# A change to a kernel

A Trainium2 kernel in raw Bass. Each change is traced through the code before it is run; then its result is given, and at the end why.

## The inputs

From the reference program:

~~~python
D_MODEL = 2048
BATCH = 1
SEQ = 1024
DEPTH = 1
DEC_BATCH = 8
DEC_SEQ = 8
PAST_LEN = 8192
PAGE_SIZE = 128
HEAD = 64
D_R = D_MODEL // 2
H_R = D_R // HEAD
R_W = 64
R_A = 64
D_SHIFT = 3 * D_R + R_W + R_A
CHUNK = 128
D_G = D_MODEL // 2
N_GROUPS = 8
GW = D_G // N_GROUPS
N_IN = D_SHIFT + D_R + 3 * D_G + 2 * D_MODEL
RMS_EPS = 1e-6
LN_EPS = 1e-5
GN_EPS = 64e-5
kernel_name = "rwkv7_chunk_sgu_gated_hybrid_step"
_drawn_inputs = setup_inputs
def setup_inputs(seed: int = 0) -> dict:
    key = jax.random.key(seed)
    ks = jax.random.split(key, 32)
    nrm = lambda k, shape, s: jax.random.normal(k, shape, jnp.float32) * s
    return {
        "x_prompt": nrm(ks[0], (BATCH, SEQ, D_MODEL), 1.0),
        "x_sample": nrm(ks[1], (DEC_BATCH, DEC_SEQ, D_MODEL), 1.0),
        "state_wkv": nrm(ks[2], (DEPTH, DEC_BATCH, H_R, HEAD, HEAD), 0.3),
        "state_shift": nrm(ks[3], (DEPTH, DEC_BATCH, 1, D_SHIFT), 1.0),
        "norm_g": 1.0 + nrm(ks[4], (DEPTH, D_MODEL), 0.05),
        "w_in": nrm(ks[5], (DEPTH, D_MODEL, N_IN), D_MODEL ** -0.5),
        "shift_mu": jax.random.uniform(ks[6], (DEPTH, D_SHIFT), jnp.float32, 0.1, 0.9),
        "w0": nrm(ks[7], (DEPTH, D_R), 0.5),
        "w2": nrm(ks[8], (DEPTH, R_W, D_R), 0.5 * R_W ** -0.5),
        "a0": nrm(ks[9], (DEPTH, D_R), 0.1),
        "a2": nrm(ks[10], (DEPTH, R_A, D_R), R_A ** -0.5),
        "k_k": 0.85 + nrm(ks[11], (DEPTH, D_R), 0.05),
        "k_a": 1.0 + nrm(ks[12], (DEPTH, D_R), 0.05),
        "r_k": nrm(ks[13], (DEPTH, H_R, HEAD), 0.1),
        "lnx_g": 1.0 + nrm(ks[14], (DEPTH, D_R), 0.05),
        "lnx_b": nrm(ks[15], (DEPTH, D_R), 0.02),
        "sgu_ln_g": 1.0 + nrm(ks[16], (DEPTH, D_G), 0.05),
        "sgu_ln_b": nrm(ks[17], (DEPTH, D_G), 0.02),
        "sgu_w": nrm(ks[18], (DEPTH, N_GROUPS, CHUNK, CHUNK), CHUNK ** -0.5),
        "sgu_b": 1.0 + nrm(ks[19], (DEPTH, N_GROUPS, CHUNK), 0.1),
        "w_proj_a": nrm(ks[20], (DEPTH, D_R, D_MODEL), D_R ** -0.5),
        "w_proj_b": nrm(ks[21], (DEPTH, D_G, D_MODEL), D_G ** -0.5),
        "w_out": nrm(ks[22], (DEPTH, D_MODEL, D_MODEL), D_MODEL ** -0.5),
        "final_norm_g": 1.0 + nrm(ks[23], (D_MODEL,), 0.05),
    }
def setup_inputs(seed=0):
    import zlib
    import numpy as np
    out = dict(_drawn_inputs(seed))
    spreads = {}
    factors = {'k_k': 4.522, 'lnx_g': 3.905, 'lnx_b': 8.0, 'sgu_ln_b': 2.882}
    for name, (base, spread) in spreads.items():
        noise = np.random.default_rng([zlib.crc32(name.encode()), seed]).standard_normal(out[name].shape)
        drawn = base * np.exp(spread * noise) if base else spread * noise
        out[name] = __import__('jax').numpy.asarray(drawn.astype(out[name].dtype))
    for name, factor in factors.items():
        out[name] = (out[name] * factor).astype(out[name].dtype)
    return out
~~~

## The kernel

This version passes the check below. Parts that the changes do not touch are left out, as marked.

~~~python
from contextlib import ExitStack
import concourse.bass as bass
from concourse import mybir
P = 128
D_MODEL, D_R, D_G = 2048, 1024, 1024
KT = D_MODEL // P
KH = D_R // P
HEAD = 64
PAIRS = D_R // P
PROMPT, BATCH, STEPS = 1024, 8, 8
SAMPLE = BATCH * STEPS
TOK = PROMPT + SAMPLE
NCH = 364
TP = 3 * NCH
ZO = 4
ZW = ZO + TP
PAD = TP - TOK
CH = 64
NCHUNK = PROMPT // CH
Q = 128
T_R, T_K, T_V, T_LR, T_GR = 0, 8, 16, 24, 25
T_U, T_VG, T_GG, T_GA, T_GB, NTILE = 33, 41, 49, 57, 73, 89
# ... lines 23 to 28 left out
MUL, ADD, SUB = ALU.mult, ALU.add, ALU.subtract
# ... lines 30 to 71 left out
    def sb(self, name, shape, dt=F32):
        return self.stack.enter_context(self.nc.sbuf_tensor(name, shape, dt))
    def ps(self, name, shape):
        return self.stack.enter_context(self.nc.psum_tensor(name, shape, F32))
    def sem(self, name):
        self.sems.append(self.nc.alloc_semaphore(name))
        return self.sems[-1]
# ... lines 79 to 83 left out
class Gemm:
    def __init__(self, nc, sc, tag, wt, kts, xh, xl, koff):
        self.nc, self.wt, self.kts, self.xh, self.xl, self.koff = nc, wt, kts, xh, xl, koff
# ... lines 87 to 106 left out
    def products(self, pe, i, s, before=lambda k: None):
        pe.wait_ge(self.lo_ready[s], i + 1)
        pe.wait_ge(self.evacuated[s], i)
        for k in range(self.kts):
# ... lines 111 to 113 left out
            for w, x in ((self.wh, self.xh), (self.wh, self.xl), (self.wl, self.xh)):
                for c in range(3):
                    mm = pe.matmul(self.acc[s][:, c, 0:NCH], w[s][:, k * P:(k + 1) * P],
                                   x[:, kx, c * NCH:(c + 1) * NCH],
                                   start=(k == 0 and w is self.wh and x is self.xh),
# ... lines 119 to 130 left out
def phase_in(nc, xT, norm_g, wt, z):
    with ExitStack() as stack:
        sc = Scope(nc, stack)
        xh = sc.sb("in_xh", [P, KT, TP], F32R)
        xl = sc.sb("in_xl", [P, KT, TP], F32R)
        gm = Gemm(nc, sc, "in", wt, KT, xh, xl, (0, 0))
        stage = [sc.sb(f"in_stage{s}", [P, ZW]) for s in range(2)]
        sqb = [b[:, ZO:ZW] for b in stage]
# ... lines 139 to 141 left out
        rstd = sc.sb("in_rstd", [P, TP])
        xr = [sc.sb(f"in_x{n}", [P, TP]) for n in range(2)]
        ring = [xr[0][:, :], xr[1][:, :], rstd[:, :], gm.raw[1][:, 0:TP]]
# ... lines 145 to 148 left out
        stored = [sc.sem(f"in_stored{s}") for s in range(2)]
        turns = NTILE // 2
        x = lambda n: ring[n % 4]
        with nc.Block() as block:
            @block.sync
            def _(sp):
                sp.dma_start(g_sb[:, :], norm_g).then_inc(g_loaded, 16)
                gm.load(sp, 0, 0, 0)
                for n in range(KT):
# ... lines 158 to 160 left out
                    sp.dma_start(x(n)[:, 0:TOK], xT[n]).then_inc(x_loaded[n % 4], 16)
# ... lines 162 to 170 left out
            def _(pool):
                pool.memset(ones[:, :], 1.0 / D_MODEL).then_inc(const_ready, 1)
                pool.memset(eps[:, :], RMS_EPS).then_inc(const_ready, 1)
                pool.memset(stage[0][:, 0:ZO], 0.0).then_inc(const_ready, 1)
                pool.memset(stage[1][:, 0:ZO], 0.0).then_inc(const_ready, 1)
                for b in ring:
                    pool.memset(b[:, TOK:TP], 0.0).then_inc(const_ready, 1)
            @block.scalar
            def _(act):
# ... lines 180 to 188 left out
                def store(g, i, s):
                    act.wait_ge(gm.evacuated[s], i + 1)
                    act.dma_start(tile_of(z, g), stage[s][:, :]).then_inc(stored[s], 16)
                in_slots(act, NTILE, store)
                act.wait_ge(stored[0], 16 * (NTILE - turns))
                act.wait_ge(stored[1], 16 * turns)
            @block.vector
            def _(dve):
# ... lines 197 to 199 left out
                for n in range(KT):
                    dve.wait_ge(x_loaded[n % 4], 16 * (n // 4 + 1))
                    dve.tensor_scalar(xh[:, n, :], x(n), g_sb[:, n:n + 1], None, MUL).then_inc(xh_ready, 1)
                    dve.wait_ge(xh_ready, n + 1)
                    dve.scalar_tensor_tensor(xl[:, n, :], x(n), g_sb[:, n:n + 1], xh[:, n, :].bitcast(F32), MUL,
# ... lines 205 to 209 left out
                def evacuate(i, s):
                    dve.wait_ge(gm.group_done[s], i + 1)
                    dve.wait_ge(stored[s], i * 16)
                    dve.tensor_tensor(pieces(stage[s][:, ZO:ZW]), gm.sums(s), pieces(rstd[:, :]),
                                      MUL).then_inc(gm.evacuated[s], 1)
# ... lines 215 to 244 left out
def phase_rwkv(nc, z, lowrank, lr_bias, mu, par, table, shiftT, stateT, yT, shift_out, swkv_out, pwkv_out):
    with ExitStack() as stack:
        sc = Scope(nc, stack)
        sb, sem = sc.sb, sc.sem
        H2 = slice(0, HEAD), slice(HEAD, P)
        FOUR = slice(0, 4), slice(4, 8)
# ... lines 251 to 262 left out
        kk, sq = big("kk"), big("sq")
# ... lines 264 to 298 left out
        xr = pl[2][:, :, :].rearrange("p u (j c) -> p u j c", j=2)
# ... lines 300 to 304 left out
        MM, LL, LT, EE, BB = (L0, L1, L2, L3), (L0, L2), (L1, L3), (E0, E1), (B0, B1)
# ... lines 306 to 310 left out
        lrmix_ready, lr_ready, wa_done, sig_ready = sem("lrmix_ready"), sem("lr_ready"), sem("wa_done"), sem("sig_ready")
# ... lines 312 to 319 left out
        gs_ready, gate_ready, wc_ready = sem("gs_ready"), sem("gate_ready"), sem("wc_ready")
# ... lines 321 to 347 left out
        def sync_load(sp, c):
            if is_sample(c):
                z_at, g_at = ZO + PROMPT - 1, ZO + PROMPT
            elif isinstance(c, int):
                z_at, g_at = c * CH + (ZO - 1), c * CH + ZO
            else:
                z_at, g_at = sp.snap(c * CH + (ZO - 1)), sp.snap(c * CH + ZO)
            cols = (lambda at, n: slice(at, at + n)) if isinstance(c, int) else bass.ds
            after(sp, mix_ready, c * 2)
            sp.dma_start(zin[:, :, :], z[0:N_SHIFT, :, cols(z_at, CH + 1)].rearrange("n p c -> p n c")
# ... lines 358 to 360 left out
            after(sp, gate_ready, c)
            sp.dma_start(gin[:, :, :], z[T_GR:T_GR + PAIRS, :, cols(g_at, CH)].rearrange("n p c -> p n c")
                         ).then_inc(gin_loaded, 16)
        def v_diff(dve, c):
# ... lines 365 to 379 left out
            dve.tensor_scalar(mix[:, T_LR, :], mix[:, T_LR, :], mu_sb[:, T_LR:T_LR + 1], None, MUL).then_inc(lrs_ready, 1)
            dve.wait_ge(lrs_ready, c + 1)
            dve.tensor_tensor(mix[:, T_LR, :], mix[:, T_LR, :], cur[:, T_LR, :], ADD).then_inc(lrmix_ready, 1)
        def p_scale(pool, c):
            pool.wait_ge(diff_ready, c + 1)
            pool.tensor_tensor(mix[:, 0:T_LR, :], mix[:, 0:T_LR, :],
                               mu_sb[:, 0:T_LR].unsqueeze(2).broadcast_to([P, T_LR, CH]), MUL).then_inc(scaled_ready, 1)
# ... lines 387 to 395 left out
        def t_lowrank(pe, c):
            pe.wait_ge(lr_ready, c * 2 + 2)
            after(pe, bkt_ready, c * 2)
            for f in range(2):
                for p in range(4 * f, 4 * f + 4):
                    out, cols = by(EE[f], 4)[:, p % 4, :], slice(p * P, (p + 1) * P)
                    pe.matmul(out, lrw[:, cols], lr[:, :, :].rearrange("p j c -> p (j c)"), start=True, stop=False)
                    mm = pe.matmul(out, lrb[:, cols], lr_one, start=False, stop=True)
                mm.then_inc(wa_done, 1)
        def a_sigmoids(act, c):
            for f in range(2):
                act.wait_ge(wa_done, c * 2 + f + 1)
                nc.scalar.activation(swa[:, :, FOUR[f], :].rearrange("p j u c -> p u j c"),
                                     bank[EE[f]][:, :].rearrange("p (u j c) -> p u j c", u=4, j=2),
                                     ACT.Sigmoid).then_inc(sig_ready, 1)
        def a_gate(act, c):
            act.wait_ge(gin_loaded, c * 16 + 16)
            nc.scalar.activation(gs[:, :, :], gin[:, :, :], ACT.Sigmoid).then_inc(gs_ready, 1)
        def v_scan(dve, c):
            dve.wait_ge(sig_ready, c * 2 + 2)
            dve.tensor_tensor_scan(flat(cum[:, :, :]), resets[is_sample(c)], flat(sw), 0.0, MUL, ADD).then_inc(cum_ready, 1)
        def v_k(dve, c):
            dve.scalar_tensor_tensor(k2[:, :, :], sa, -1.0, k_a, ADD, MUL).then_inc(t1_ready, 1)
            dve.wait_ge(t1_ready, c + 1)
            dve.scalar_tensor_tensor(k2[:, :, :], k2[:, :, :], 1.0, k, ADD, MUL).then_inc(k2_ready, 1)
        def p_early(pool, c):
            pool.wait_ge(mix_ready, c * 2 + 1)
            pool.tensor_tensor(kk[:, :, :], k, k_k, MUL).then_inc(kkr_ready, 1)
# ... lines 424 to 426 left out
            pool.tensor_tensor(rk[:, :, :], r, k2[:, :, :], MUL).then_inc(rk_ready, 1)
            pool.wait_ge(rk_ready, c + 1)
            pool.tensor_tensor(rk[:, :, :], rk[:, :, :], r_k, MUL).then_inc(rkp_ready, 1)
            pool.wait_ge(exp_ready, c * 3 + 2)
            pool.tensor_tensor(bk[:, :, 1, :], k2[:, :, :], en[:, :, :], MUL).then_inc(k_ready, 1)
        def a_exps(act, c):
            act.wait_ge(cum_ready, c + 1)
            nc.scalar.activation(ep[:, :, :], cum[:, :, :], ACT.Exp, scale=-DECAY).then_inc(exp_ready, 1)
            nc.scalar.activation(en[:, :, :], cum[:, :, :], ACT.Exp, scale=DECAY).then_inc(exp_ready, 1)
            act.wait_ge(cum1_ready, c + 1)
            nc.scalar.activation(em[:, :, :], cum1[:, :, :], ACT.Exp, scale=-DECAY).then_inc(exp_ready, 1)
        def a_square(act, c):
            act.wait_ge(kkr_ready, c + 1)
            nc.scalar.activation(sq[:, :, :], kk[:, :, :], ACT.Square).then_inc(sq_ready, 1)
        def t_sumsq(pe, c):
            pe.wait_ge(sq_ready, c + 1)
            pe.wait_ge(sig_ready, c * 2 + 1)
            for p in range(PAIRS):
                mm = pe.matmul(bank[E0][0:NH, 0:CH], hsum[:, p, :], sq[:, p, :], start=(p == 0), stop=(p == PAIRS - 1))
# ... lines 446 to 449 left out
        def v_norm(dve, c):
# ... lines 451 to 455 left out
            dve.tensor_tensor(rnx[:, :, :], rn[:, :].unsqueeze(1).broadcast_to([NH, PAIRS, CH]),
                              of_pair.unsqueeze(2).broadcast_to([NH, PAIRS, CH]), MUL).then_inc(rnx_ready, 1)
        def t_spread_norm(pe, c):
            pe.wait_ge(rnx_ready, c + 1)
            pe.wait_ge(sig_ready, c * 2 + 2)
# ... lines 461 to 465 left out
        def v_kk(dve, c):
            dve.wait_ge(rnb_done, c + 1)
            dve.tensor_tensor(kk[:, :, :], kk[:, :, :], by(E1, PAIRS), MUL).then_inc(kk_ready, 1)
            dve.wait_ge(kk_ready, c + 1)
            dve.tensor_tensor(bsa[:, :, :], kk[:, :, :], sa, MUL).then_inc(bsa_ready, 1)
        def v_ar(dve, c, h):
# ... lines 472 to 474 left out
            dve.scalar_tensor_tensor(a[H2[h], :, h, 0, :], kk[H2[h], :, :], -1.0, em[H2[h], :, :],
                                     MUL, MUL).then_inc(ar_ready, 1)
            dve.tensor_tensor(a[H2[h], :, h, 1, :], r[H2[h], :, :], ep[H2[h], :, :], MUL).then_inc(ar_ready, 1)
        def v_b(dve, c):
            dve.wait_ge(bonus_done, c + 1)
            after(dve, bonus_ready, c)
            dve.tensor_tensor(bv[:, :, :], by(E0, PAIRS), v, MUL).then_inc(bv_ready, 1)
            dve.wait_ge(bsa_ready, c + 1)
            after(dve, bkw_ready, c * 2)
            dve.tensor_tensor(bk[:, :, 0, :], bsa[:, :, :], en[:, :, :], MUL).then_inc(b_ready, 1)
# ... lines 485 to 508 left out
        def v_mask(dve, c):
            msk = masks[is_sample(c)].unsqueeze(1).broadcast_to([P, 4, P])
            after(dve, u_done, c * 2 - 2)
            for q in range(4):
                dve.wait_ge(m_done, c * 4 + q + 1)
                dve.tensor_tensor(pb(m, c)[:, 2 * q:2 * q + 2, :, :, :].rearrange("p u h j c -> p (u h) (j c)"),
                                  by(MM[q], 4), msk, MUL).then_inc(m_ready, 1)
# ... lines 516 to 520 left out
        def p_mid(pool, c):
# ... lines 522 to 524 left out
            for j in range(2):
                if is_sample(c):
                    split = lambda ap: ap.rearrange("p u (b t) -> p u b t", t=STEPS)
                    pool.tensor_tensor(split(bkw[:, :, j, :]), split(bk[:, :, j, :]),
                                       split(ep[:, :, :])[:, :, :, STEPS - 1:STEPS].broadcast_to(
                                           [P, PAIRS, BATCH, STEPS]), MUL).then_inc(bkw_ready, 1)
                else:
                    pool.tensor_tensor(bkw[:, :, j, :], bk[:, :, j, :], ep[:, :, CH - 1:CH].broadcast_to([P, PAIRS, CH]),
                                       MUL).then_inc(bkw_ready, 1)
            pool.wait_ge(gs_ready, c + 1)
            after(pool, yo_ready, c - 1)
            pool.tensor_tensor(pb(gate, c)[:, :, :], gs[:, :, :], gin[:, :, :], MUL).then_inc(gate_ready, 1)
# ... lines 537 to 554 left out
        def v_tt(dve, c):
            dve.wait_ge(at_ready, c * 2 + 2)
            dve.tensor_tensor(pb(tt, c)[:, :, :], at[:, :, :], diag2[:, :].unsqueeze(1).broadcast_to([P, PAIRS, P]),
                              MUL).then_inc(tt_ready, 1)
# ... lines 559 to 591 left out
        def v_level(dve, c, n):
# ... lines 593 to 595 left out
            for f in range(2):
                dve.wait_ge(lp_done, (c * NL + n) * 2 + f + 1)
                dve.tensor_tensor(halves_of(pl[n][:, FOUR[f], :], b)[0], halves_of(by(LL[f], 4), b)[0],
                                  lmask[n][:, :].rearrange("p (n b) -> p n b", b=b), MUL).then_inc(lp_ready, 1)
            for f in range(2):
                if not last:
                    dst = halves_of(t[:, FOUR[f], :], b)[0]
                    dve.wait_ge(lt_done, (c * (NL - 1) + n) * 2 + f + 1)
                    dve.tensor_tensor(dst, dst, halves_of(by(LL[f], 4), b)[0], ADD).then_inc(lt_ready, 1)
                dst = halves_of(pb(tt, c)[:, FOUR[f], :], b)[1]
                dve.wait_ge(ltt_done, (c * NL + n) * 2 + f + 1)
                dve.tensor_tensor(dst, dst, halves_of(by(LT[f], 4), b)[1], ADD).then_inc(ltt_ready, 1)
        def t_rhs(pe, c):
# ... lines 609 to 611 left out
            for f in range(2):
                if sample:
                    pe.wait_ge(xr_ready, f + 1)
                for p in range(4 * f, 4 * f + 4):
                    for h in range(2):
                        out = by(BB[f], 4)[H2[0], p % 4, H2[h]]
                        if sample:
                            pe.matmul(out, xr[:, p, 0, :], ident[:, H2[h]], start=True, stop=False)
# ... lines 620 to 666 left out
        def v_decay(dve, c, b=0):
# ... lines 668 to 671 left out
            dve.tensor_tensor(stw[:, :, :], src, pb(wc, c)[:, :, at_b:at_b + 1].broadcast_to([P, PAIRS, HEAD]),
                              MUL).then_inc(stw_ready, 1)
        def v_state(dve, c):
            for b in range(BATCH if is_sample(c) else 1):
                dst = sts[:, b, :, :] if is_sample(c) else st[:, :, :]
# ... lines 677 to 680 left out
                for f in range(2):
                    dve.wait_ge(s_done, (c + b) * 2 + f + 1)
                    for h in range(2):
                        dve.tensor_tensor(dst[H2[h], FOUR[f], :], stw[H2[h], FOUR[f], :],
# ... lines 685 to 707 left out
        def a_sd(act, c):
            act.wait_ge(var_done, c + 1)
            nc.scalar.activation(sd[:, :], bank[B0][0:NH, 0:CH], ACT.Sqrt, scale=1.0 / HEAD,
                                 bias=eps[0:NH, 0:1]).then_inc(sd_ready, 1)
        def v_rs(dve, c):
# ... lines 713 to 715 left out
            dve.tensor_tensor(rsx[:, :, :], rs[:, :].unsqueeze(1).broadcast_to([NH, PAIRS, CH]),
                              of_pair.unsqueeze(2).broadcast_to([NH, PAIRS, CH]), MUL).then_inc(rsx_ready, 1)
# ... lines 718 to 720 left out
        def v_scale(dve, c):
            dve.wait_ge(rsb_done, c + 1)
            dve.tensor_tensor(y[:, :, :], y[:, :, :], by(B0, PAIRS), MUL).then_inc(yn_ready, 1)
        def p_out(pool, c):
            pool.wait_ge(yn_ready, c + 1)
            pool.tensor_tensor(y[:, :, :], y[:, :, :], lnx_g, MUL).then_inc(yg_ready, 1)
# ... lines 727 to 731 left out
            pool.tensor_tensor(yo[:, :, :], y[:, :, :], pb(gate, c)[:, :, :], MUL).then_inc(yo_ready, 1)
        def a_store(act, c):
            dst = yT[:, :, PROMPT:TOK] if is_sample(c) else yT[:, :, c * CH:(c + 1) * CH] if isinstance(c, int) \
                else yT[:, :, bass.ds(c * CH, CH)]
            act.wait_ge(yo_ready, c + 1)
            act.dma_start(dst.rearrange("n p c -> p n c"), yo[:, :, :]).then_inc(y_stored, 16)
# ... lines 738 to 754 left out
        def v_sample_y(dve):
# ... lines 756 to 758 left out
            dve.tensor_tensor(y[:, :, :], by(B1, PAIRS), xr[:, :, 1, :], ADD).then_inc(y_ready, 1)
        def a_sample(act):
            for b in range(BATCH):
# ... lines 762 to 764 left out
                nc.scalar.activation(zmask[b % 2][:, :, :], pb(zz, SMP)[:, :, :], ACT.Copy,
                                     scale=rmask[:, b:b + 1]).then_inc(zmask_ready, 1)
# ... lines 767 to 876 left out
        with nc.Block() as block:
            @block.sync
            def _(sp):
                sync_load(sp, 0)
                for dst, src in ((mu_sb[:, :], mu), (par_sb[:, :, :], par), (tab[:, :], table), (lrw[:, :], lowrank),
                                 (lrb[:, :], lr_bias)):
                    sp.dma_start(dst, src).then_inc(par_loaded, 16)
# ... lines 884 to 902 left out
                p_early(pool, 0)
                all_steps(pool, pool_step)
                p_out(pool, SMP)
            @block.scalar
            def _(act):
                act.wait_ge(par_loaded, 80)
                act.wait_ge(filled, 1 + len(pool_fills))
                scalar_early(act, 0)
                all_steps(act, scalar_step)
                a_sample_x(act)
                a_rhs(act, SMP)
                a_u(act, SMP)
                a_sample(act)
                a_ysq(act, SMP)
                a_sd(act, SMP)
                a_store(act, SMP)
            @block.vector
            def _(dve):
                for b in dve_fills:
                    dve.memset(full(b), 0.0).then_inc(dve_filled, 1)
                dve.wait_ge(dve_filled, len(dve_fills))
                dve.wait_ge(filled, 1 + len(pool_fills))
                dve.wait_ge(par_loaded, 80)
                v_diff(dve, 0)
                v_mix(dve, 0)
                v_scan(dve, 0)
                v_k(dve, 0)
                v_norm(dve, 0)
                v_kk(dve, 0)
                for h in range(2):
                    v_ar(dve, 0, h)
                v_b(dve, 0)
                all_steps(dve, vector_step)
                dve.wait_ge(sts_loaded, 16)
                v_decay(dve, SMP)
                v_sample_y(dve)
                v_state(dve, SMP)
                v_center(dve, SMP)
                v_rs(dve, SMP)
                v_scale(dve, SMP)
            @block.tensor
            def _(pe):
                pe.wait_ge(par_loaded, 80)
                pe.wait_ge(filled, 1 + len(pool_fills))
                pe.wait_ge(dve_filled, len(dve_fills))
                t_lowrank(pe, 0)
                t_sumsq(pe, 0)
                t_spread_norm(pe, 0)
                t_bonus(pe, 0)
                all_steps(pe, tensor_step)
                t_sample(pe)
                pe.wait_ge(ltt_ready, (SMP * NL + last_level(SMP) + 1) * 2)
                t_rhs(pe, SMP)
                t_u(pe, SMP)
                t_y(pe, SMP)
                t_state(pe, SMP)
                t_mean(pe, SMP)
                t_var(pe, SMP)
                t_spread_sd(pe, SMP)
def phase_sgu(nc, z, wT, bias, ln_par, sT, vn_out):
    with ExitStack() as stack:
        sc = Scope(nc, stack)
        sb, sem = sc.sb, sc.sem
        G = PAIRS
# ... lines 967 to 973 stand in the diff
        bb = sb("sgu_bb", [P, G, Q])
        lnp = sb("sgu_ln", [P, 2, G])
        ones, ident, eps = sb("sgu_ones", [P, P]), sb("sgu_ident", [P, P]), sb("sgu_eps", [P, 1])
        mean, var = sc.ps("sgu_mean", [P, 3, 512]), sc.ps("sgu_var", [P, 3, 512])
        mixed = [sc.ps(f"sgu_mixed{j}", [P, 512]) for j in range(2)]
        turned = [mean[:, j, :] for j in range(2)]
        vg_loaded = [sem(f"vg_loaded{n}") for n in range(G)]
        w_loaded, w8_loaded, w8_zero = sem("sgu_w_loaded"), sem("sgu_w8_loaded"), sem("sgu_w8_zero")
        const0, const_ready, w_ready = sem("sgu_const0"), sem("sgu_const_ready"), sem("sgu_w_ready")
# ... lines 983 to 990 stand in the diff
            @block.sync
            def _(sp):
# ... lines 993 to 1011 stand in the diff
            @block.gpsimd
            def _(pool):
                pool.dma_start(wm[:, :, :], wT.rearrange("g s t -> s g t")).then_inc(w_loaded, 16)
                pool.dma_start(bb[:, :, :], bias.unsqueeze(0).broadcast_to([P, G, Q])).then_inc(w_loaded, 16)
                pool.dma_start(lnp[:, :, :], ln_par).then_inc(w_loaded, 16)
                pool.memset(w8[:, :, :], 0.0).then_inc(w8_zero, 1)
                pool.memset(ones[:, :], 1.0 / D_G).then_inc(const_ready, 1)
                pool.memset(eps[:, :], LN_EPS).then_inc(const_ready, 1)
                pool.memset(ident[:, :], 0.0).then_inc(const0, 1)
                pool.wait_ge(const0, 1)
                pool.affine_select(out=ident[:, :], in_=ident[:, :], pattern=[[-1, P]], compare_op=ALU.not_equal,
                                   fill=1.0, base=0, channel_multiplier=1).then_inc(const_ready, 1)
                pool.wait_ge(w8_zero, 1)
                for b in range(BATCH):
                    e = slice(b * STEPS, (b + 1) * STEPS)
                    pool.dma_start(w8[e, :, e], wT[:, 0:STEPS, 0:STEPS].rearrange("g s t -> s g t")).then_inc(w8_loaded, 16)
                pool.wait_ge(w_loaded, 48)
                pool.wait_ge(const_ready, 3)
                pool.affine_select(out=wm[:, :, :], in_=wm[:, :, :], pattern=[[0, G], [1, Q]], compare_op=ALU.is_ge,
                                   fill=0.0, base=0, channel_multiplier=-1).then_inc(w_ready, 1)
                pool.wait_ge(w8_loaded, 16 * BATCH)
                pool.wait_ge(w_ready, 1)
# ... lines 1034 to 1065 stand in the diff
                        if e >= 2:
                            act.wait_ge(mix_done, e - 1)
                        if j < 2:
                            nc.scalar.activation(vt[e % 2][:, :, :].rearrange("p c t -> p (c t)"), turned[e % 2],
                                                 ACT.Copy).then_inc(vt_ready, 1)
                        else:
                            nc.scalar.activation(vt[e % 2][0:SAMPLE, 0, :], turned[e % 2][0:SAMPLE, 0:P],
                                                 ACT.Copy).then_inc(vt_ready, 1)
            @block.vector
            def _(dve):
                dve.wait_ge(mean_done, 1)
                for n in range(G):
                    dve.tensor_tensor(pieces(vn[:, n, :]), pieces(vn[:, n, :]), mean[:, :, 0:NCH], SUB).then_inc(vc_ready, 1)
                dve.wait_ge(rt_ready, 1)
                dve.reciprocal(rs[:, :], rs[:, :]).then_inc(rs_ready, 1)
                dve.wait_ge(rs_ready, 1)
# ... lines 1082 to 1088 stand in the diff
                        e = 3 * n + j
                        dst, src = so[n % 2][:, cols(j)], mixed[e % 2][:, :]
                        dve.wait_ge(mix_done, e + 1)
                        if j < 2:
                            dst4 = dst.rearrange("p (c t) -> p c t", t=Q)
                            dve.tensor_tensor(dst4, src.rearrange("p (c t) -> p c t", t=Q),
                                              bb[:, n, :].unsqueeze(1).broadcast_to([P, 4, Q]), ADD).then_inc(mix_read, 1)
                        else:
                            dst4 = dst.rearrange("p (c t) -> p c t", t=STEPS)
                            dve.tensor_tensor(dst4, src[:, 0:SAMPLE].rearrange("p (c t) -> p c t", t=STEPS),
# ... lines 1099 to 1105 stand in the diff
                for n in range(G):
                    pe.wait_ge(vg_loaded[n], 16)
                    for c in range(3):
                        mm = pe.matmul(mean[:, c, 0:NCH], ones[:, :], vn[:, n, c * NCH:(c + 1) * NCH],
                                       start=(n == 0), stop=(n == G - 1))
                mm.then_inc(mean_done, 1)
                for n in range(G):
                    pe.wait_ge(sq_ready, n + 1)
                    for c in range(3):
                        mm = pe.matmul(var[:, c, 0:NCH], ones[:, :], sqb[n % 2][:, c * NCH:(c + 1) * NCH],
                                       start=(n == 0), stop=(n == G - 1))
                    mm.then_inc(sq_summed, 1)
                pe.wait_ge(w_ready, 2)
                def turn(e):
                    n, j = e // 3, e % 3
                    pe.wait_ge(vn_ready, n + 1)
                    if e >= 2:
                        pe.wait_ge(vt_ready, e - 1)
                    if j < 2:
                        for c in range(4):
                            o = j * 512 + c * Q
                            mm = pe.transpose(turned[e % 2][:, c * Q:(c + 1) * Q], vn[:, n, o:o + Q], ident[:, :])
                    else:
                        mm = pe.transpose(turned[e % 2][0:SAMPLE, 0:P], vn[:, n, PROMPT:TOK], ident[:, :])
                    mm.then_inc(turn_done, 1)
                turn(0)
                for e in range(3 * G):
                    n, j = e // 3, e % 3
                    if e + 1 < 3 * G:
                        turn(e + 1)
                    pe.wait_ge(vt_ready, e + 1)
                    if e >= 2:
                        pe.wait_ge(mix_read, e - 1)
                    if j < 2:
                        for c in range(4):
                            mm = pe.matmul(mixed[e % 2][:, c * Q:(c + 1) * Q], vt[e % 2][:, c, :], wm[:, n, :],
                                           start=True, stop=True)
                    else:
                        mm = pe.matmul(mixed[e % 2][:, 0:SAMPLE], vt[e % 2][0:SAMPLE, 0, :], w8[:, n, :],
                                       start=True, stop=True)
                    mm.then_inc(mix_done, 1)
class Operand:
    RING = 4
    def __init__(self, sc, tag, tiles, xh, xl, gm, ring):
        self.tiles, self.xh, self.xl, self.gm = tiles, xh, xl, gm
        self.ring = [sc.sb(f"{tag}_xs{n}", [P, TP]) for n in range(ring)]
        self.loaded = [sc.sem(f"{tag}_x_loaded{n}") for n in range(ring)]
        self.xh_ready, self.pad_ready = sc.sem(f"{tag}_xh_ready"), sc.sem(f"{tag}_pad_ready")
    def load(self, engine):
        r = len(self.ring)
        for n, tile in enumerate(self.tiles):
            if n >= r:
                engine.wait_ge(self.gm.x_ready, n - r + 1)
            engine.dma_start(self.ring[n % r][:, 0:TOK], tile).then_inc(self.loaded[n % r], 16)
    def pad(self, engine):
        for b in self.ring:
            engine.memset(b[:, TOK:TP], 0.0).then_inc(self.pad_ready, 1)
    def split(self, dve):
        r = len(self.ring)
        dve.wait_ge(self.pad_ready, r)
        for n in range(len(self.tiles)):
            x = self.ring[n % r]
            dve.wait_ge(self.loaded[n % r], 16 * (n // r + 1))
            dve.tensor_copy(self.xh[:, n, :], x[:, :]).then_inc(self.xh_ready, 1)
            dve.wait_ge(self.xh_ready, n + 1)
            dve.tensor_tensor(self.xl[:, n, :], x[:, :], self.xh[:, n, :].bitcast(F32), SUB).then_inc(self.gm.x_ready, 1)
def phase_merge(nc, z, yT, sT, wt, mT):
    with ExitStack() as stack:
        sc = Scope(nc, stack)
        xh, xl = sc.sb("mg_xh", [P, KT, TP], F32R), sc.sb("mg_xl", [P, KT, TP], F32R)
        gm = Gemm(nc, sc, "mg", wt, KH, xh, xl, (0, KH))
        op = Operand(sc, "mg", [d[n, :, 0:TOK] for d in (yT, sT) for n in range(KH)], xh, xl, gm, 4)
        gate = [sc.sb(f"mg_gate{s}", [P, TP]) for s in range(2)]
        part = [sc.sb(f"mg_part{s}", [P, TP]) for s in range(2)]
        mo = sc.sb("mg_out", [P, TP])
        gate_loaded = [sc.sem(f"mg_gate_loaded{s}") for s in range(2)]
        sig_ready, part_ready = sc.sem("mg_sig_ready"), sc.sem("mg_part_ready")
        m_ready, stored = sc.sem("mg_m_ready"), sc.sem("mg_m_stored")
        with nc.Block() as block:
            @block.sync
            def _(sp):
                def load(g, i, s):
                    gm.load(sp, g, i, s)
                    sp.wait_ge(part_ready, i * 2)
                    sp.dma_start(gate[s][:, :], tile_of(z, i + (T_GA, T_GB)[s])[:, ZO:ZW]).then_inc(gate_loaded[s], 16)
                in_slots(sp, 2 * KT, load)
            @block.scalar
            def _(act):
                op.load(act)
                def step(g, i, s):
                    act.wait_ge(gate_loaded[s], i * 16 + 16)
                    nc.scalar.activation(gate[s][:, :], gate[s][:, :], ACT.Sigmoid).then_inc(sig_ready, 1)
                    act.wait_ge(gm.group_done[s], i + 1)
                    act.wait_ge(m_ready, i)
                    nc.scalar.activation(pieces(part[s][:, :]), gm.sums(s), ACT.Copy).then_inc(gm.evacuated[s], 1)
                    if s == 1:
                        act.wait_ge(m_ready, i + 1)
                        act.dma_start(tile_of(mT, i), mo[:, :]).then_inc(stored, 16)
                in_slots(act, 2 * KT, step)
                act.wait_ge(stored, KT * 16)
            @block.gpsimd
            def _(pool):
                op.pad(pool)
                def step(g, i, s):
                    pool.wait_ge(sig_ready, i * 2 + s + 1)
                    pool.wait_ge(gm.evacuated[s], i + 1)
                    pool.tensor_tensor(part[s][:, :], part[s][:, :], gate[s][:, :], MUL).then_inc(part_ready, 1)
                    if s == 1:
                        pool.wait_ge(part_ready, i * 2 + 2)
                        pool.wait_ge(stored, i * 16)
                        pool.tensor_tensor(mo[:, :], part[0][:, :], part[1][:, :], ADD).then_inc(m_ready, 1)
                in_slots(pool, 2 * KT, step)
            @block.vector
            def _(dve):
                for s in range(2):
                    gm.split(dve, 0, s)
                op.split(dve)
                with dve.Fori(1, KT) as i:
                    for s in range(2):
                        gm.split(dve, i, s)
            @block.tensor
            def _(pe):
                in_slots(pe, 2 * KT, lambda g, i, s: gm.products(pe, i, s))
def phase_out(nc, xT, mT, wt, hT, ssq_dram):
    with ExitStack() as stack:
# ... lines 1231 to 1239 stand in the diff
            @block.sync
            def _(sp):
                in_slots(sp, KT, lambda g, i, s: gm.load(sp, g, i, s))
            @block.scalar
            def _(act):
                op.load(act)
                act.wait_ge(gm.x_ready, KT)
                def step(g, i, s):
                    act.wait_ge(h_ready, g)
                    act.dma_start(xr[:, 0:TOK], tile_of(xT, g)).then_inc(x_loaded, 16)
                    act.wait_ge(gm.group_done[s], i + 1)
                    act.wait_ge(stored, g * 16)
                    act.wait_ge(sq_ready, g)
                    nc.scalar.activation(pieces(h[:, :]), gm.sums(s), ACT.Copy).then_inc(gm.evacuated[s], 1)
                    act.wait_ge(h_ready, g + 1)
                    act.dma_start(tile_of(hT, g), h[:, :]).then_inc(stored, 16)
                in_slots(act, KT, step)
                act.wait_ge(ssq_ready, KT + 1)
                act.dma_start(ssq_dram, ssq[:, :]).then_inc(ssq_stored, 16)
                act.wait_ge(stored, KT * 16)
                act.wait_ge(ssq_stored, 16)
            @block.gpsimd
            def _(pool):
                op.pad(pool)
                pool.memset(ssq[:, :], 0.0).then_inc(ssq_ready, 1)
                def step(g, i, s):
                    pool.wait_ge(x_loaded, g * 16 + 16)
                    pool.wait_ge(gm.evacuated[s], i + 1)
                    pool.tensor_tensor(h[:, :], h[:, :], xr[:, :], ADD).then_inc(h_ready, 1)
                    pool.wait_ge(h_ready, g + 1)
                    pool.wait_ge(ssq_ready, g + 1)
                    pool.tensor_tensor(sq[:, :], h[:, :], h[:, :], MUL).then_inc(sq_ready, 1)
                    pool.wait_ge(sq_ready, g + 1)
                    pool.tensor_tensor(ssq[:, :], ssq[:, :], sq[:, :], ADD).then_inc(ssq_ready, 1)
                in_slots(pool, KT, step)
            @block.vector
            def _(dve):
                for s in range(2):
                    gm.split(dve, 0, s)
                op.split(dve)
                with dve.Fori(1, KT // 2) as i:
                    for s in range(2):
                        gm.split(dve, i, s)
            @block.tensor
            def _(pe):
                in_slots(pe, KT, lambda g, i, s: gm.products(pe, i, s))
def phase_final(nc, hT, ssq_dram, final_g, outT):
    with ExitStack() as stack:
        sc = Scope(nc, stack)
        h = sc.sb("fin_h", [P, KT, TP])
        o = [sc.sb(f"fin_o{n}", [P, TP]) for n in range(4)]
        ssq, rs = sc.sb("fin_ssq", [P, TP]), sc.sb("fin_rs", [P, TP])
        g_sb, eps, ones = sc.sb("fin_g", [P, KT]), sc.sb("fin_eps", [P, 1]), sc.sb("fin_ones", [P, P])
        ms = sc.ps("fin_ms", [P, 3, 512])
        h_loaded = [sc.sem(f"fin_h_loaded{n}") for n in range(KT)]
        ssq_loaded, const_ready, ms_done = sc.sem("fin_ssq_loaded"), sc.sem("fin_const_ready"), sc.sem("fin_ms_done")
        rt_ready, rs_ready, o_ready = sc.sem("fin_rt_ready"), sc.sem("fin_rs_ready"), sc.sem("fin_o_ready")
        stored = [sc.sem(f"fin_stored{n}") for n in range(4)]
        with nc.Block() as block:
            @block.sync
            def _(sp):
                sp.dma_start(ssq[:, :], ssq_dram).then_inc(ssq_loaded, 16)
                sp.dma_start(g_sb[:, :], final_g).then_inc(ssq_loaded, 16)
# ... lines 1303 to 1309 left out
            def _(pe):
                pe.wait_ge(const_ready, 2)
                pe.wait_ge(ssq_loaded, 32)
                for c in range(3):
                    mm = pe.matmul(ms[:, c, 0:NCH], ones[:, :], ssq[:, c * NCH:(c + 1) * NCH], start=True, stop=True)
                mm.then_inc(ms_done, 1)
            @block.scalar
            def _(act):
# ... lines 1318 to 1320 left out
                for n in range(KT):
                    act.wait_ge(o_ready, n + 1)
                    act.dma_start(outT[n], o[n % 4][:, 0:TOK]).then_inc(stored[n % 4], 16)
                for s in stored:
                    act.wait_ge(s, KT // 4 * 16)
            @block.vector
            def _(dve):
# ... lines 1328 to 1331 left out
                for n in range(KT):
                    dve.wait_ge(h_loaded[n], 16)
                    if n >= 4:
                        dve.wait_ge(stored[n % 4], n // 4 * 16)
                    dve.scalar_tensor_tensor(o[n % 4][:, :], h[:, n, :], g_sb[:, n:n + 1], rs[:, :], MUL,
                                             MUL).then_inc(o_ready, 1)
OUTPUTS = {
    "outT": (KT, P, TOK), "shift_out": (P, N_SHIFT, 1 + BATCH), "pwkv_out": (P, PAIRS, HEAD),
    "swkv_out": (P, BATCH, PAIRS, HEAD), "vn_out": (P, PAIRS, SAMPLE),
}
def program(nc, a):
    scratch = lambda name, shape: nc.dram_tensor(name, shape, F32, kind="Internal").ap()
    z = scratch("z", (NTILE, P, ZW))
    yT, sT = scratch("yT", (PAIRS, P, TP)), scratch("sT", (PAIRS, P, TP))
    mT, hT, ssq = scratch("mT", (KT, P, TP)), scratch("hT", (KT, P, TP)), scratch("ssq", (P, TP))
# ... lines 1347 to 1349 left out
    phase_sgu(nc, z, a["sgu_wT"], a["sgu_b"], a["ln_par"], sT, a["vn_out"])
    phase_merge(nc, z, yT, sT, a["w_proj"], mT)
    phase_out(nc, a["xT"], mT, a["w_out"], hT, ssq)
    phase_final(nc, hT, ssq, a["final_g"], a["outT"])
def layouts(inputs):
# ... lines 1355 to 1357 left out
    tok = np.concatenate([x["x_prompt"].reshape(PROMPT, D_MODEL), x["x_sample"].reshape(SAMPLE, D_MODEL)])
    tiles = lambda w: w.reshape(w.shape[0] // P, P, -1, P).transpose(2, 1, 0, 3).reshape(w.shape[1] // P, P, -1)
    out = {
        "xT": tok.T.reshape(KT, P, TOK),
# ... lines 1362 to 1379 left out
def kernel(**inputs):
# ... lines 1381 to 1391 left out
    tok = got["outT"].reshape(D_MODEL, TOK).T
# ... lines 1393 to 1396 left out
    vn = got["vn_out"].transpose(2, 1, 0).reshape(1, BATCH, STEPS, D_G)
    back = np.ascontiguousarray
    return (back(tok[:PROMPT]).reshape(1, PROMPT, D_MODEL), back(tok[PROMPT:]).reshape(BATCH, STEPS, D_MODEL),
            back(pwkv), back(shift[0:1]).reshape(1, 1, 1, -1), back(swkv), back(shift[1:]).reshape(1, BATCH, 1, -1),
            back(vn))
~~~

## The check

Each version is built for the chip and then run in the instruction-level simulator with its race detector on. The run must end, and the outputs must be finite and agree with the reference within bounds. A version can fail by a data race, a semaphore race, a deadlock, NaN or inf, wrong values, a read of memory that it has not written, or a refusal by the build. The simulator fills memory that was never written with NaN and refuses most reads of bytes that still belong to an earlier tile.

## Change 1, to the kernel above

~~~diff
--- before.py
+++ after.py
@@ -967,7 +967,8 @@
         vn = sb("vn", [P, G, TP])
         sqb = [sb(f"sgu_sq{n}", [P, TP]) for n in range(2)]
         rs = sb("sgu_rs", [P, TP])
-        u, gg, sg = ([sb(f"sgu_{n}{j}", [P, TP]) for j in range(2)] for n in ("u", "g", "sg"))
+        ug, gg = sb("sgu_ug", [P, G, TP]), sb("sgu_gg", [P, G, TP])
+        sg = [sb(f"sgu_sg{j}", [P, TP]) for j in range(4)]
         so = [sb(f"sgu_out{j}", [P, TP]) for j in range(2)]
         vt = [sb(f"sgu_vt{j}", [P, 4, Q]) for j in range(2)]
         wm, w8 = sb("sgu_wm", [P, G, Q]), sb("sgu_w8", [SAMPLE, G, SAMPLE])
@@ -983,8 +984,9 @@
         mean_done, vc_ready, sq_ready, sq_summed = sem("sgu_mean_done"), sem("vc_ready"), sem("sgu_sq_ready"), sem("sgu_sq_summed")
         rt_ready, rs_ready, vs_ready, vn_ready = sem("sgu_rt_ready"), sem("sgu_rs_ready"), sem("vs_ready"), sem("vn_ready")
         turn_done, vt_ready, mix_done, mix_read = sem("turn_done"), sem("vt_ready"), sem("sgu_mix_done"), sem("sgu_mix_read")
-        ug_loaded = [sem(f"ug_loaded{j}") for j in range(2)]
-        sig_ready, su_ready, gate_ready, out_ready = sem("sgu_sig_ready"), sem("su_ready"), sem("sgu_gate_ready"), sem("sgu_out_ready")
+        ug_loaded = [sem(f"ug_loaded{j}") for j in range(G)]
+        sig_ready, gate_ready, ug_ready = sem("sgu_sig_ready"), sem("sgu_gate_ready"), sem("ug_ready")
+        out_ready = sem("sgu_out_ready")
         stored, vn_stored = [sem(f"sgu_stored{j}") for j in range(2)], sem("vn_stored")
         cols = lambda j: slice(j * 512, (j + 1) * 512) if j < 2 else slice(PROMPT, TOK)
         with nc.Block() as block:
@@ -993,19 +995,14 @@
                 for n in range(G):
                     sp.dma_start(vn[:, n, :], z[T_VG + n, :, ZO:ZW]).then_inc(vg_loaded[n], 16)
                 for n in range(G):
-                    j = n % 2
-                    if n >= 2:
-                        sp.wait_ge(out_ready, n - 1)
-                    sp.dma_start(u[j][:, :], z[T_U + n, :, ZO:ZW]).then_inc(ug_loaded[j], 16)
-                    sp.dma_start(gg[j][:, :], z[T_GG + n, :, ZO:ZW]).then_inc(ug_loaded[j], 16)
-                    if n >= 1:
-                        sp.wait_ge(out_ready, n)
-                        sp.dma_start(sT[n - 1, :, 0:TOK], so[1 - j][:, 0:TOK]).then_inc(stored[1 - j], 16)
-                    if n == 1:
+                    sp.dma_start(gg[:, n, :], z[T_GG + n, :, ZO:ZW]).then_inc(ug_loaded[n], 16)
+                    sp.dma_start(ug[:, n, :], z[T_U + n, :, ZO:ZW]).then_inc(ug_loaded[n], 16)
+                for n in range(G):
+                    sp.wait_ge(out_ready, 3 * n + 3)
+                    sp.dma_start(sT[n, :, 0:TOK], so[n % 2][:, 0:TOK]).then_inc(stored[n % 2], 16)
+                    if n == 0:
                         sp.wait_ge(vn_ready, G)
                         sp.dma_start(vn_out, vn[:, :, PROMPT:TOK]).then_inc(vn_stored, 16)
-                sp.wait_ge(out_ready, G)
-                sp.dma_start(sT[G - 1, :, 0:TOK], so[(G - 1) % 2][:, 0:TOK]).then_inc(stored[(G - 1) % 2], 16)
                 for j in range(2):
                     sp.wait_ge(stored[j], G // 2 * 16)
                 sp.wait_ge(vn_stored, 16)
@@ -1034,32 +1031,38 @@
                 pool.affine_select(out=w8[:, :, :], in_=w8[:, :, :], pattern=[[0, G], [1, SAMPLE]], compare_op=ALU.is_ge,
                                    fill=0.0, base=0, channel_multiplier=-1).then_inc(w_ready, 1)
                 for n in range(G):
-                    j = n % 2
                     pool.wait_ge(sig_ready, n + 1)
-                    pool.tensor_tensor(sg[j][:, 0:TOK], sg[j][:, 0:TOK], gg[j][:, 0:TOK], MUL).then_inc(gate_ready, 1)
+                    pool.tensor_tensor(gg[:, n, :], gg[:, n, :], sg[n % 4][:, :], MUL).then_inc(gate_ready, 1)
                     pool.wait_ge(gate_ready, n + 1)
-                    pool.wait_ge(su_ready, 3 * n + 3)
-                    pool.tensor_tensor(so[j][:, 0:TOK], so[j][:, 0:TOK], sg[j][:, 0:TOK], MUL).then_inc(out_ready, 1)
+                    pool.tensor_tensor(ug[:, n, :], ug[:, n, :], gg[:, n, :], MUL).then_inc(ug_ready, 1)
             @block.scalar
             def _(act):
+                def sigmoid(n):
+                    act.wait_ge(ug_loaded[n], 32)
+                    if n >= 4:
+                        act.wait_ge(gate_ready, n - 3)
+                    nc.scalar.activation(sg[n % 4][:, :], gg[:, n, :], ACT.Sigmoid).then_inc(sig_ready, 1)
+                for n in range(4):
+                    sigmoid(n)
                 for n in range(G):
                     act.wait_ge(vc_ready, n + 1)
                     if n >= 2:
                         act.wait_ge(sq_summed, n - 1)
                     nc.scalar.activation(sqb[n % 2][:, :], vn[:, n, :], ACT.Square).then_inc(sq_ready, 1)
+                    if n % 2:
+                        sigmoid(4 + n // 2)
                 act.wait_ge(sq_summed, G)
                 act.wait_ge(const_ready, 3)
                 nc.scalar.activation(pieces(rs[:, :]), var[:, :, 0:NCH], ACT.Sqrt, bias=eps[:, 0:1]).then_inc(rt_ready, 1)
                 act.wait_ge(w_loaded, 48)
-                for n in range(G):
+                def scale(n):
                     act.wait_ge(vs_ready, n + 1)
                     nc.scalar.activation(vn[:, n, :], vn[:, n, :], ACT.Identity, scale=lnp[:, 0, n:n + 1],
                                          bias=lnp[:, 1, n:n + 1]).then_inc(vn_ready, 1)
+                scale(0)
                 for n in range(G):
-                    act.wait_ge(ug_loaded[n % 2], 32 * (n // 2 + 1))
-                    if n >= 2:
-                        act.wait_ge(out_ready, n - 1)
-                    nc.scalar.activation(sg[n % 2][:, 0:TOK], gg[n % 2][:, 0:TOK], ACT.Sigmoid).then_inc(sig_ready, 1)
+                    if n + 1 < G:
+                        scale(n + 1)
                     for j in range(3):
                         e = 3 * n + j
                         act.wait_ge(turn_done, e + 1)
@@ -1082,7 +1085,7 @@
                 for n in range(G):
                     dve.tensor_tensor(vn[:, n, :], vn[:, n, :], rs[:, :], MUL).then_inc(vs_ready, 1)
                 for n in range(G):
-                    dve.wait_ge(ug_loaded[n % 2], 32 * (n // 2 + 1))
+                    dve.wait_ge(ug_ready, n + 1)
                     if n >= 2:
                         dve.wait_ge(stored[n % 2], n // 2 * 16)
                     for j in range(3):
@@ -1099,7 +1102,7 @@
                                               bb[:, n, 0:STEPS].unsqueeze(1).broadcast_to([P, BATCH, STEPS]),
                                               ADD).then_inc(mix_read, 1)
                         dve.wait_ge(mix_read, e + 1)
-                        dve.tensor_tensor(dst, dst, u[n % 2][:, cols(j)], MUL).then_inc(su_ready, 1)
+                        dve.tensor_tensor(dst, dst, ug[:, n, cols(j)], MUL).then_inc(out_ready, 1)
             @block.tensor
             def _(pe):
                 pe.wait_ge(const_ready, 3)
@@ -1231,9 +1234,9 @@
         sc = Scope(nc, stack)
         xh, xl = sc.sb("out_xh", [P, KT, TP], F32R), sc.sb("out_xl", [P, KT, TP], F32R)
         gm = Gemm(nc, sc, "out", wt, KT, xh, xl, (0, 0))
-        op = Operand(sc, "out", [mT[n, :, 0:TOK] for n in range(KT)], xh, xl, gm, 2)
-        xr, h = op.ring
-        sq, ssq = sc.sb("out_sq", [P, TP]), sc.sb("out_ssq", [P, TP])
+        op = Operand(sc, "out", [mT[n, :, 0:TOK] for n in range(KT)], xh, xl, gm, 4)
+        xr, h, sq = op.ring[0:3]
+        ssq = sc.sb("out_ssq", [P, TP])
         x_loaded, h_ready, sq_ready = sc.sem("out_xr_loaded"), sc.sem("h_ready"), sc.sem("out_sq_ready")
         ssq_ready, stored, ssq_stored = sc.sem("ssq_ready"), sc.sem("h_stored"), sc.sem("ssq_stored")
         with nc.Block() as block:
~~~

### Trace

1. Hunks in diff order.
   - Buffers: `u`, `gg`, `sg` pairs become `ug`, `gg` of `[P, G, TP]`, and `sg` becomes four tiles.
   - Semaphores: `ug_loaded` grows to 8, `su_ready` goes, `ug_ready` comes, and `out_ready` is now incremented by VectorE.
   - Sync: all gate loads are issued first; the stores of `so` follow in a second loop, with the `vn_out` store inside its trip n=0.
   - Pool: computes gg·sg into `gg`, then ug·gg into `ug`.
   - Scalar: sigmoids are moved early, and `scale(n + 1)` is interleaved with the copies into `vt`.
   - Vector: waits `ug_ready`, multiplies by `ug`, increments `out_ready`.
   - `phase_out`: the ring goes from 2 to 4; `sq` becomes `op.ring[2]`.

2. SGU space. One `[P, TP]` tile is 1092·4 = 4368 bytes. `vn`, `ug`, `gg` take 3·34944 = 104832; `sqb`, `rs`, `sg`, `so` are 9 tiles, 39312. `vt`, `wm`, `w8`, `bb` are 14336 and the small constants about 1.1 KB. The total is near 159.6 KB, well below 208 KiB per partition.

3. `phase_out` space. Is one more tile too much? `xh` and `xl` take 139776 bytes, the ring 17472, `ssq` 4368: 161616 plus the Gemm. `phase_in` has the same Gemm shape (`KT`), the same `xh`/`xl`, two `[P, ZW]` stages (8768), `rstd` and two `xr` (13104): 161648 plus the Gemm, before its constants. That phase already builds, so the new total is smaller than one that fits.

4. SGU gate loads. `ug_loaded[n]` receives exactly two DMAs, and `act.wait_ge(ug_loaded[n], 32)` needs both in full, so no partial count satisfies it. No later load overwrites a loaded tile, so removing the old slot waits on the loading side is harmless.

5. The sigmoid and pool path. For n=0..3, `sg[n]` is fresh. `sigmoid(4)` is called at act trip n=1 and waits `gate_ready` ≥ 1, which is the pool multiply that read `sg[0]`. `sigmoid(7)` is called at trip 7 and waits `gate_ready` ≥ 4. Could this stall? The pool reaches its loop after its own weight loads and selects, and for trip 0 needs only `sig_ready` ≥ 1, so it moves on. The pool's write of `gg[:, n, :]` follows `sig_ready`, which follows the sigmoid's read. Its access to `ug[:, n, :]` is ordered after the load through the same chain. VectorE reads `ug` after `ug_ready` ≥ n+1. All names are written before being read, all in SBUF.

6. The interleaved scales. `scale(0)` precedes the loop; trip n runs `scale(n + 1)`, then three copies e=3n..3n+2. So `vn_ready` reaches 8 only when `scale(7)` runs, at act trip n=6, after copies e=0..17. Previously all eight scales ran before any copy. Who waits for `vn_ready` = 8? SP does, at `sp.wait_ge(vn_ready, G)`.

7. SP's second loop. Trip 0 waits `out_ready` ≥ 3, stores `so[0]` into `stored[0]`, then waits `vn_ready` ≥ 8 before anything else. Only afterwards does trip 1 store `so[1]` and increment `stored[1]`. Does something between here and `scale(7)` need `stored[1]`? VectorE does: `if n >= 2: dve.wait_ge(stored[n % 2], n // 2 * 16)`. At n=2 it needs `stored[0]` ≥ 16, already supplied by trip 0. At n=3 it needs `stored[1]` ≥ 16.

8. Running it by hand. VectorE completes e=0..8 (n=0..2), so `mix_read` = 9, then stops at n=3 on `stored[1]`.
   - TensorE: the mix for e needs `mix_read` ≥ e-1. e=10 needs 9 and runs; e=11 needs 10 and stops. `mix_done` stays at 11. `turn(12)` was issued before that stop; it needs `vn_ready` ≥ 5, given by `scale(4)` at act trip 3.
   - ScalarE: the copy e needs `mix_done` ≥ e-1. Trip 4 runs `scale(5)`, making `vn_ready` = 6, and copy e=12 needs 11 and runs. Copy e=13 needs `mix_done` ≥ 12 (and `turn_done` ≥ 14, whose turn is not issued either). It stops.
   - SP: still waits for `vn_ready` ≥ 8 with the value at 6.

9. Could anything free the ring of waits? `stored[1]` is incremented only by SP's odd-n stores, and all of them come after the `vn_ready` wait in SP's program order. `vn_ready` is incremented only by `scale`, in ScalarE's program order behind copy e=17. Copy e=17 needs `mix_done` ≥ 16, so the mix for e=15, so `mix_read` ≥ 14, which lies in VectorE's n=4. VectorE cannot leave n=3. The cycle SP → ScalarE → TensorE → VectorE → SP is independent of timing. The Trainium skill's hang page names just this, an unsatisfiable set of semaphore waits, as a usual cause of a hang.

10. `phase_out`, remaining. `op.pad` clears four tiles and `split` waits for 4. Loads for n ≥ 4 wait `x_ready` ≥ n-3, after tile n-4 was split. `sq` reuses ring[2], last read at split n=14; ScalarE's `act.wait_ge(gm.x_ready, KT)` precedes the `xr` load and evacuation that the pool awaits before writing `sq`. The rewriting of `sq` waits `ssq_ready` ≥ g+1, after the earlier add read it. This hunk is ordered, though the run does not reach it.

11. Weighing. The space sums fit, the new reads are ordered, and no competing fault stands in the printed lines before VectorE's fourth group. The `vn_out` wait, placed between the stores of `so[0]` and `so[1]`, closes a wait cycle on every schedule: `vn_ready` should stop at 6 and `stored[1]` at 0. The forecast is a deadlock in the SGU phase.

Verdict before the run: it deadlocks (chance of passing: 2 in 100).

### Result

The version deadlocked.

~~~text
DeadlockException: Deadlock detected!
simulate(): machine quiescent with 9 timeline(s) still parked — deadlock:
  Core 0: DVE waits for SP, SP waits for ACT, ACT waits for PE, PE waits for DVE.
  The program has branches, so an instruction said to be still to come may never run.
  Core 0: DVE is stuck at I-6093 (EventSemaphore, just before kernel.py:1097): sgu_stored1 (Sem139) is 0 and must be >= 16. SP I-5819 (DMACopy, kernel.py:1002) would add 16, but comes 1 instruction after I-5817, where SP is stuck; 3 more instructions would add to it.
  Core 0: SP is stuck at I-5817 (DMACopy, kernel.py:1005): vn_ready (Sem121) is 6 and must be >= 8. ACT I-5999 (Activation, kernel.py:1060) would add 1, but comes 4 instructions after I-5993, where ACT is stuck; 1 more instruction would add to it.
  Core 0: ACT is stuck at I-5993 (EventSemaphore, just before kernel.py:1072): turn_done (Sem122) is 13 and must be >= 14. PE I-6356 (Matmult, kernel.py:1130) would add 1, but comes 5 instructions after I-6350, where PE is stuck; 10 more instructions would add to it.
  Core 0: PE is stuck at I-6350 (Matmult, kernel.py:1147): sgu_mix_read (Sem125) is 9 and must be >= 10. DVE I-6094 (TensorTensor, kernel.py:1097) would add 1, but comes 1 instruction after I-6093, where DVE is stuck; 14 more instructions would add to it.
  ... the rest is left out
~~~

## Trying a fix

Steps 6 to 9 found this fault. The message confirms the cycle: `sgu_stored1` 0 of 16 for DVE, `vn_ready` 6 of 8 for SP, `turn_done` 13 of 14 for ACT, and `sgu_mix_read` 9 of 10 for PE. The `vn_out` wait must follow the stores.

~~~diff
--- before.py
+++ after.py
@@ -1001,5 +1001,5 @@
                     sp.wait_ge(out_ready, 3 * n + 3)
                     sp.dma_start(sT[n, :, 0:TOK], so[n % 2][:, 0:TOK]).then_inc(stored[n % 2], 16)
-                    if n == 0:
+                    if n == G - 1:
                         sp.wait_ge(vn_ready, G)
                         sp.dma_start(vn_out, vn[:, :, PROMPT:TOK]).then_inc(vn_stored, 16)
~~~

Every store of `so` now precedes the wait for `vn_ready`. The last store needs `out_ready` 24, by when `scale(7)`, which precedes copy e=18, has run. `vn` is not written after its scales, and SP still waits for `vn_stored`. Moving the wait only to n=1 would still block trip 2, which VectorE's n=4 needs. The remaining risk is a fault in the interleaved scales or in `phase_out`, which the first run never reached; steps 5 and 10 find those ordered. Chance of passing: 91 in 100.

The patched version passed the check.

The pass confirms that moving the `vn_out` wait and store into the last trip cures the deadlock; it was not run on a chip. The change's buffers and order of scales stay; the `vn_out` store gives up its overlap with the later groups.

"The `vn_out` wait must follow the stores" is too strong: by the code, following the store of trip n=2 is enough. Step 5 orders the sigmoid and pool path; the interleaved scales are step 6.

## Why change 1 failed

The rule, from the code and the message: a wait placed before an increment must not depend on it. In the kernel before the change, all eight scales came before any copy, so `vn_ready` reached its final count without any store of `so`. A chip would hang too (not run): the waits are unsatisfiable on any schedule, a cause that the Trainium skill's page on debugging hangs names.

The trace in hindsight. Steps 6 to 9 decided it and hold, and the recount gives the message's values. ScalarE's first unmet wait at copy e=13 is `turn_done` ≥ 14, which step 8 sets down in parentheses beside `mix_done` ≥ 12; both are unmet.

Step 3 compares two phases through the Gemm body, which is left out. The pass of the patched version settles that both phases fit, and raises no objection to the gate path of step 5, which the failing run had entered (ScalarE was past all eight sigmoids), or to the reused ring of step 10, which that run did not reach.

To carry over. When a producer loop is interleaved with work that waits on other engines, find each wait for a count that the producer reaches only after some of that work, and check that no increment which that part of the work needs, directly or through other engines, stands behind the wait in its queue.
